# A change to a kernel

A Trainium2 kernel in Tile. Each change is traced through the code before it is run; then its result is given, and at the end why.

## The inputs

From the reference program:

~~~python
D_MODEL = 1024
BATCH = 1
SEQ = 256
DEPTH = 2
MLA_HEADS = 8
MLA_NOPE_DIM = 64
MLA_ROPE_DIM = 32
MLA_V_DIM = 64
MLA_Q_LORA = 256
MLA_KV_LORA = 128
ROPE_THETA = 10000.0
FOX_HEADS = 8
FOX_HEAD_DIM = 64
Q_BLOCK = 128
D_FF = 3584
N_EXPERTS = 8
TOP_K = 2
RMS_EPS = 1e-6
MLA_WIDTH = MLA_HEADS * MLA_V_DIM
FOX_WIDTH = FOX_HEADS * FOX_HEAD_DIM
MLA_QK_DIM = MLA_NOPE_DIM + MLA_ROPE_DIM
IN_WIDTHS = (MLA_Q_LORA, MLA_KV_LORA, MLA_ROPE_DIM, FOX_WIDTH, FOX_WIDTH, FOX_WIDTH, FOX_HEADS, D_MODEL, D_MODEL)
IN_COLS = sum(IN_WIDTHS)
N_DENSE = (DEPTH + 1) // 2
N_MOE = DEPTH // 2
kernel_name = "hybrid_mla_fox_gated_moe_adaln"
_drawn_inputs = setup_inputs
def setup_inputs(seed: int = 0) -> dict:
    key = jax.random.key(seed)
    ks = iter(jax.random.split(key, 40))
    def nrm(shape, scale):
        return jax.random.normal(next(ks), shape, jnp.float32) * scale
    def gain(shape):
        return 1.0 + nrm(shape, 0.02)
    x = nrm((BATCH, SEQ, D_MODEL), 1.0)
    c = nrm((BATCH, D_MODEL), 1.0)
    offsets = jax.random.randint(next(ks), (BATCH, 1), 0, 2048, dtype=jnp.int32)
    positions = offsets + jnp.arange(SEQ, dtype=jnp.int32)[None, :]
    return {
        "x": x,
        "c": c,
        "positions": positions,
        "ada_w": nrm((DEPTH, 2, D_MODEL, 3 * D_MODEL), 0.5 * D_MODEL ** -0.5),
        "ada_b": nrm((DEPTH, 2, 3 * D_MODEL), 0.02),
        "norm_mix_g": gain((DEPTH, D_MODEL)),
        "norm_ffn_g": gain((DEPTH, D_MODEL)),
        "w_in": nrm((DEPTH, D_MODEL, IN_COLS), D_MODEL ** -0.5),
        "b_forget": jax.random.uniform(next(ks), (DEPTH, FOX_HEADS), jnp.float32, 1.0, 4.0),
        "q_norm_g": gain((DEPTH, MLA_Q_LORA)),
        "w_uq": nrm((DEPTH, MLA_Q_LORA, MLA_HEADS * MLA_QK_DIM), MLA_Q_LORA ** -0.5),
        "kv_norm_g": gain((DEPTH, MLA_KV_LORA)),
        "w_ukv": nrm((DEPTH, MLA_KV_LORA, MLA_HEADS * (MLA_NOPE_DIM + MLA_V_DIM)), MLA_KV_LORA ** -0.5),
        "w_branch_mla": nrm((DEPTH, MLA_WIDTH, D_MODEL), MLA_WIDTH ** -0.5),
        "w_branch_fox": nrm((DEPTH, FOX_WIDTH, D_MODEL), FOX_WIDTH ** -0.5),
        "w_out": nrm((DEPTH, D_MODEL, D_MODEL), D_MODEL ** -0.5),
        "dense_w_gate": nrm((N_DENSE, D_MODEL, D_FF), D_MODEL ** -0.5),
        "dense_w_up": nrm((N_DENSE, D_MODEL, D_FF), D_MODEL ** -0.5),
        "dense_w_down": nrm((N_DENSE, D_FF, D_MODEL), D_FF ** -0.5),
        "moe_w_router": nrm((N_MOE, D_MODEL, N_EXPERTS), D_MODEL ** -0.5),
        "moe_w_gate": nrm((N_MOE, N_EXPERTS, D_MODEL, D_FF), D_MODEL ** -0.5),
        "moe_w_up": nrm((N_MOE, N_EXPERTS, D_MODEL, D_FF), D_MODEL ** -0.5),
        "moe_w_down": nrm((N_MOE, N_EXPERTS, D_FF, D_MODEL), D_FF ** -0.5),
        "final_norm_g": gain((D_MODEL,)),
    }
def setup_inputs(seed=0):
    import zlib
    import numpy as np
    out = dict(_drawn_inputs(seed))
    spreads = {}
    factors = {'norm_mix_g': 8.0,
     'norm_ffn_g': 3.563,
     'q_norm_g': 8.0,
     'kv_norm_g': 8.0,
     'final_norm_g': 2.908}
    for name, (base, spread) in spreads.items():
        noise = np.random.default_rng([zlib.crc32(name.encode()), seed]).standard_normal(out[name].shape)
        drawn = base * np.exp(spread * noise) if base else spread * noise
        out[name] = __import__('jax').numpy.asarray(drawn.astype(out[name].dtype))
    for name, factor in factors.items():
        out[name] = (out[name] * factor).astype(out[name].dtype)
    return out
~~~

## The kernel

This version passes the check below. Parts that the changes do not touch are left out, as marked.

~~~python
from contextlib import ExitStack
import concourse.bass as bass
import concourse.tile as tile
from concourse import mybir
from concourse._compat import with_exitstack
F32 = mybir.dt.float32
F32R = mybir.dt.float32r
BF16 = mybir.dt.bfloat16
I32 = mybir.dt.int32
AF = mybir.ActivationFunctionType
OP = mybir.AluOpType
AX = mybir.AxisListType
P = 128
D = 1024
KT = D // P
S = 256
NT = S // P
DEPTH = 2
H = 8
HD = 64
FF = 3584
NE = 8
EPS = 1e-6
NEG = -1e30
TWO_PI = 6.283185307179586
INV_FREQ = [1.0, 0.5623413324356079, 0.3162277638912201, 0.17782793939113617,
# ... lines 27 to 32 left out
MAGIC = 12582912.0
RAW_BUFS = 4
RAWX_BUFS = 3
HL_BUFS = 3
class Unit:
    def __init__(self, parts, zero=None):
        self.parts = parts
        self.zero = zero
class Work:
    def __init__(self, fn):
        self.fn = fn
@with_exitstack
def trunk(
    ctx: ExitStack,
    tc: tile.TileContext,
    x, c, positions, ada_w, ada_b, norm_mix_g, norm_ffn_g, w_in, b_forget,
# ... lines 49 to 52 left out
):
    nc = tc.nc
    PSUM = bass.MemoryType.PSUM
    cst = ctx.enter_context(tc.tile_pool(name="cst", bufs=1))
    wp = ctx.enter_context(tc.tile_pool(name="wp", bufs=1))
    sm = ctx.enter_context(tc.tile_pool(name="sm", bufs=2))
    ps = ctx.enter_context(tc.tile_pool(name="ps", bufs=1, space=PSUM))
    dr = ctx.enter_context(tc.tile_pool(name="dr", bufs=1, space=bass.MemoryType.DRAM))
    def pA():
        return ps.tile([P, 512], F32, tag="A", name="pA", bufs=4)
    def pB():
        return ps.tile([P, 512], F32, tag="B", name="pB", bufs=4)
    mm = nc.tensor.matmul
    act = nc.scalar.activation
    stt = nc.vector.scalar_tensor_tensor
    tt = nc.vector.tensor_tensor
    ts = nc.vector.tensor_scalar
    def bcast_rows(ap, n):
        return bass.AP(tensor=ap.tensor, offset=ap.offset, ap=[[0, P]] + [list(d) for d in ap.ap][-n:])
    class Stream:
        def __init__(self):
            self.chunks = []
            self.items = []
            self.nd = 0
            self.ni = 0
            self.out = []
            self.popped = 0
            self.deferred = []
            self.slots = [(wp, "raw", RAW_BUFS)] * RAW_BUFS
            self.turn = 0
            self.held = []
        def chunk(self, loads, items):
            ch = {"loads": loads, "tile": None}
            self.chunks.append(ch)
            for k, it in enumerate(items):
                self.items.append((ch, it, k == len(items) - 1))
        def dma(self):
            if self.nd >= len(self.chunks):
                return
            if self.nd == 3:
                nc.sync.dma_start(xs, x[0].rearrange("(t p) d -> p t d", p=P))
            ch = self.chunks[self.nd]
            self.nd += 1
            pool, tag, bufs = self.slots[self.turn % len(self.slots)]
            self.turn += 1
            t = pool.tile([P, 2048], F32, tag=tag, name="raw", bufs=bufs)
            ch["tile"] = t
            for dst, src in ch["loads"]:
                nc.sync.dma_start(dst(t), src)
        def prime(self):
            for _ in range(RAW_BUFS):
                self.dma()
        def widen(self, pool, n):
            k = self.turn % len(self.slots)
            self.slots = [(pool, "rawx", n)] * n + self.slots[k:] + self.slots[:k]
            self.turn = 0
            for _ in range(n):
                self.dma()
        def step(self):
            ch, it, last = self.items[self.ni]
            self.ni += 1
            raw = ch["tile"]
            if isinstance(it, Work):
                it.fn(raw)
            else:
                hi = wp.tile([P, 2048], F32R, tag="hi", name="hi", bufs=HL_BUFS)
                lo = wp.tile([P, 2048], F32R, tag="lo", name="lo", bufs=HL_BUFS)
                if it.zero is not None:
                    nc.gpsimd.memset(it.zero(hi).bitcast(F32), 0.0)
                    nc.gpsimd.memset(it.zero(lo).bitcast(F32), 0.0)
                for dst, src in it.parts:
                    act(dst(hi), src(raw), AF.Copy)
                for dst, src in it.parts:
                    tt(dst(lo), src(raw), dst(hi), op=OP.subtract)
                self.out.append((hi, lo))
            if last:
                self.dma()
        def run_deferred(self, force=False):
            rest = []
            for n, fn in self.deferred:
                if force or n <= 0:
                    fn()
                else:
                    rest.append((n - 1, fn))
            self.deferred = rest
        def defer(self, n, fn):
            self.deferred.append((n, fn))
        def hold(self, a, take):
            self.held.append([a, take, None])
        def late_pe(self):
            for h in self.held:
                h[2] = pA()
                mm(h[2], ones, h[0], start=True, stop=True)
        def late_dve(self):
            for a, take, p in self.held:
                take(p)
            self.held = []
        def pop(self):
            self.run_deferred()
            self.popped += 1
            while len(self.out) < self.popped + HL_BUFS - 1 and self.ni < len(self.items):
                self.step()
            return self.out[self.popped - 1]
    W = Stream()
    full = lambda n=2048: (lambda t: t[:, :n])
    grid = lambda n, k=KT, a=0, b=None: (
        lambda t: t[:, :k * n].rearrange("p (k f) -> p k f", f=n)[:, :, a:n if b is None else b])
    rows = lambda w: w.rearrange("(k p) f -> p k f", p=P)
    def chunk_ws(w, a, n=256):
        W.chunk([(grid(n, w.shape[0] // P), rows(w[:, a:a + n]))], [Unit([(full(w.shape[0] // P * n),) * 2])])
    def chunk_wm(w, a):
        for h in range(2):
            W.chunk([(grid(512, 4), rows(w[512 * h:512 * h + 512, a:a + 512]))], [Unit([(full(),) * 2])])
    def chunk_rows(w, r):
        for h in range(2):
            W.chunk([(grid(D, 2), rows(w[r + 256 * h:r + 256 * h + 256, :]))], [Unit([(full(),) * 2])])
    def chunk_in_a(l):
        chunk_ws(w_in[l], 0)
        raw_a = lambda a, b: grid(160, KT, a, b)
        raw_f = lambda t: t[:, KT * 160:KT * 168].rearrange("p (k f) -> p k f", f=8)
        dst = lambda a, b: grid(256, KT, a, b)
        parts = [(dst(0, 128), raw_a(0, 128)), (dst(128, 136), raw_f),
                 (dst(160, 176), raw_a(144, 160)), (dst(176, 192), raw_a(128, 144)),
                 (dst(192, 224), raw_a(128, 160)), (dst(224, 256), raw_a(128, 160))]
        W.chunk([(raw_a(0, 160), rows(w_in[l][:, 256:416])), (raw_f, rows(w_in[l][:, 1952:1960]))],
                [Unit(parts, zero=dst(136, 160))])
    def chunk_lora(l):
        raw_q = lambda a, b: (lambda t: t[:, :1536].rearrange("p (k h f) -> p k h f", k=2, h=H)[:, :, :, a:b])
        dst = lambda a, b: (lambda t: t[:].rearrange("p (k h f) -> p k h f", k=2, h=H)[:, :, :, a:b])
        W.chunk([(grid(768, 2), rows(w_uq[l]))],
                [Unit([(dst(0, 96), raw_q(0, 96)), (dst(96, 112), raw_q(80, 96)), (dst(112, 128), raw_q(64, 80))])])
        W.chunk([(full(1024), w_ukv[l])],
                [Unit([(lambda t, b=b: t[:, b * 512:b * 512 + 512].rearrange("p (h f) -> p h f", f=HD),
                        grid(P, H, b * HD, b * HD + HD)) for b in range(2)])])
    def chunk_ada(l, i, j, fn):
        for h in range(2):
            W.chunk([(grid(512, 4), rows(ada_w[l, i][512 * h:512 * h + 512, j * 512:j * 512 + 512]))],
                    [Work(lambda raw, h=h: fn(raw, h))])
    xp = ctx.enter_context(tc.tile_pool(name="xp", bufs=1))
    ini_cm = tc.tile_pool(name="ini", bufs=1)
    ini = ini_cm.__enter__()
    xs = ini.tile([P, NT, D], F32, name="xs")
    prm = ini.tile([P, P], F32, name="prm")
    prm2 = ini.tile([14, P], F32, name="prm2")
# ... lines 197 to 202 left out
    bfc = cst.tile([8, DEPTH], F32, name="bfc")
    nc.gpsimd.dma_start(bfc, b_forget.rearrange("l h -> h l"))
    posi = cst.tile([P, S], I32, name="posi")
    nc.gpsimd.dma_start(posi, bcast_rows(positions[0], 1))
    jp = cst.tile([P, P], I32, name="jp")
    nc.gpsimd.iota(jp, pattern=[[1, P]], base=0, channel_multiplier=-1)
    ident = cst.tile([P, P], F32, name="ident")
    ts(ident, jp, 0.0, None, op0=OP.is_equal)
    ones = cst.tile([P, P], F32, name="ones")
    nc.vector.memset(ones, 1.0)
    epsc = cst.tile([P, 1], F32, name="epsc")
    nc.vector.memset(epsc, EPS)
    mask3 = cst.tile([P, 3 * P], F32, name="mask3")
# ... lines 216 to 218 left out
    one8 = cst.tile([8, S], F32, name="one8")
    nc.vector.memset(one8, 1.0)
    invr = cst.tile([1, 8, 16], F32, name="invr")
    for j, v in enumerate(INV_FREQ):
        nc.gpsimd.memset(invr[:, :, j:j + 1], v)
    prmc = cst.tile([P, P], F32, name="prmc")
    prmc2 = cst.tile([P, 14], F32, name="prmc2")
# ... lines 226 to 229 left out
    sc = cst.tile([P, KT], F32, name="sc")
    act(sc, prmc2[:, 0:8], AF.Silu)
    nc.scalar.copy(prmc, pt[:, 0:128])
    mod = [[cst.tile([P, 24], F32, name=f"mod{l}{i}") for i in range(2)] for l in range(DEPTH)]
    gsc = [[cst.tile([P, KT], F32, name=f"gsc{l}{i}") for i in range(2)] for l in range(DEPTH)]
    gate_b = {}
    accs = {}
    def ada_acc(raw, h):
        w3 = grid(512, 4)(raw)
        if h == 0:
            accs[0] = sm.tile([P, 512], F32, tag="acc", name="acc")
        a = accs[0]
        for k in range(4):
            s_ = sc[:, 4 * h + k:4 * h + k + 1]
            if h == 0 and k == 0:
                ts(a, w3[:, k, :], s_, None, op0=OP.mult)
            else:
                stt(a, w3[:, k, :], s_, a, op0=OP.mult, op1=OP.add)
        return a
    def ada_cols(l, i, j, a):
        p = pA()
        mm(p, ones, a, start=True, stop=True)
        ada_take(l, i, j, p)
    def ada_take(l, i, j, p):
        for b in range(4):
            junk = sm.tile([P, P], F32, tag="junk", name="junk")
            stt(junk, p[:, b * P:b * P + P], 1.0, ident, op0=OP.mult, op1=OP.mult,
                accum_out=mod[l][i][:, 4 * j + b:4 * j + b + 1])
        s = slice(4 * j, 4 * j + 4)
        pb = 24 * (2 * l + i)
        tt(mod[l][i][:, s], mod[l][i][:, s], prmc[:, pb + 4 * j:pb + 4 * j + 4], op=OP.add)
        if j in (2, 3):
            g0 = (96 if i == 0 else 112) + 8 * l + 4 * (j - 2)
            stt(gsc[l][i][:, 4 * (j - 2):4 * (j - 2) + 4], mod[l][i][:, s], 1.0, prmc[:, g0:g0 + 4],
                op0=OP.add, op1=OP.mult)
    def ada_first(l, i, j):
        def fn(raw, h):
            if h == 0:
                ada_acc(raw, h)
                return
            p = pA()
            w3 = grid(512, 4)(raw)
            for k in range(4):
                mm(p, sc[:, 4 + k:5 + k].to_broadcast([P, P]), w3[:, k, :], start=(k == 0), stop=False)
            mm(p, ones, accs[0], start=False, stop=True)
            ada_take(l, i, j, p)
        return fn
    def ada_fn(l, i, j, n=2):
        def fn(raw, h):
            a = ada_acc(raw, h)
            if h == 1 and n is None:
                W.hold(a, lambda p: ada_take(l, i, j, p))
            elif h == 1:
                W.defer(n, lambda: ada_cols(l, i, j, a))
        return fn
    def ada_bcast_fn(l, i, j):
        def fn(raw, h):
            a = ada_acc(raw, h)
            def take(p):
                o = (j - 4) * 512
                tt(gate_b["g"][:, o:o + 512], p, gate_b["b"][:, o:o + 512], op=OP.add)
            if h == 1:
                W.hold(a, take)
        return fn
    for j in (2, 0, 3, 1):
        chunk_ada(0, 0, j, ada_first(0, 0, j))
    for l in range(DEPTH):
        early = [(0, 0, 4), (0, 0, 5), (0, 1, 2), (0, 1, 3), (0, 1, 0), (0, 1, 1)] if l == 0 else []
        def some():
            if early:
                e = early.pop(0)
                chunk_ada(*e, ada_fn(*e))
        chunk_in_a(l)
        chunk_ws(w_in[l], 416)
# ... lines 304 to 343 left out
    trig = cst.tile([P, 3, S], F32, name="trig")
    sgn = cst.tile([P, 1], F32, name="sgn")
# ... lines 346 to 350 left out
    invc = cst.tile([P, 1], F32, name="invc")
    nc.vector.tensor_copy(invc, pt[:, 0:1])
    def rope_tables(pool):
        ang = pool.tile([P, S], F32, tag="yh0", name="ang")
        kk = pool.tile([P, S], F32, tag="yl0", name="kk")
# ... lines 356 to 365 left out
        tt(kk, kk, kk, op=OP.mult)
# ... lines 367 to 370 left out
    xT = xp.tile([P, KT, S], F32, tag="xT", name="xT")
# ... lines 372 to 379 left out
    hl_cm = tc.tile_pool(name="hl", bufs=1, reuse_waits="tile")
    hl = hl_cm.__enter__()
    class Sums:
        def __init__(self, direct):
            self.direct = direct
            self.t = None
            self.rest = []
        def add(self, k):
            sq = sm.tile([P, S], F32, tag="sq", name="sq", bufs=3)
            act(sq, xT[:, k, :], AF.Square)
            if k in self.direct:
                self.part(sq, k == self.direct[0], False)
            elif self.t is None:
                self.t = sq
            else:
                n = sm.tile([P, S], F32, tag="ssum", name="ssum", bufs=2)
                nc.gpsimd.tensor_tensor(n, self.t, sq, op=OP.add)
                self.t = n
        def part(self, sq, first, last):
            if first:
                self.p = pB()
            for t in range(NT):
                mm(self.p[:, 2 * t:2 * t + 2], sq[:, t * P:t * P + P], ones[:, 0:2], start=first and t == 0,
                   stop=last and t == NT - 1, skip_group_check=True)
    def norm_of(sums, between=None):
        sums.part(sums.t, not sums.direct, True)
        p = sums.p
        if between is not None:
            between()
        v = sm.tile([P, NT], F32, tag="nv", name="nv")
        y = sm.tile([P, NT], F32, tag="ny", name="ny")
        yi = sm.tile([P, NT], I32, tag="nyi", name="nyi")
        a = sm.tile([P, NT], F32, tag="na", name="na")
        ts(v, p[:, 0:4:2], 1.0 / D, EPS, op0=OP.mult, op1=OP.add)
        ts(yi, v[:].bitcast(I32), 1, None, op0=OP.logical_shift_right)
        ts(yi, yi, -1.0, float(0x5f3759df), op0=OP.mult, op1=OP.add)
        cur = yi[:].bitcast(F32)
        for _ in range(3):
            tt(a, cur, cur, op=OP.mult)
            stt(a, a, -0.5, v, op0=OP.mult, op1=OP.mult)
            stt(y, a, 1.5, cur, op0=OP.add, op1=OP.mult)
            cur = y
        dg = sm.tile([P, NT * P], F32, tag="dg", name="dg", bufs=1)
        for t in range(NT):
            ts(dg[:, t * P:t * P + P], ident, y[:, t:t + 1], None, op0=OP.mult)
        mm(p[:, S:2 * S], ones, dg, start=True, stop=True)
        return y, p[:, S:2 * S]
    def rms_of(pool, pss, spans):
        w = spans[-1][1]
        v = pool.tile([P, 512], F32, tag="t1", name="rmv", bufs=1)
        r = pool.tile([P, 512], F32, tag="t0", name="rms", bufs=1)
        y = sm.tile([P, 512], F32, tag="acc", name="rmy")
# ... lines 432 to 435 left out
        tt(y[:, :w], r[:, :w], r[:, :w], op=OP.mult)
        stt(y[:, :w], y[:, :w], -0.5, v[:, :w], op0=OP.mult, op1=OP.mult)
        stt(r[:, :w], y[:, :w], 1.5, r[:, :w], op0=OP.add, op1=OP.mult)
        return r
    def modulate(l, i, pss):
        _, r = norm_of(pss, W.late_pe) if isinstance(pss, Sums) else pss
        hh = hl.tile([P, KT, S], F32R, tag="hh", name="hh")
        hL = hl.tile([P, KT, S], F32R, tag="hl", name="hL")
        for k in range(KT):
            u = sm.tile([P, S], F32, tag="u", name="u", bufs=2)
            stt(u, xT[:, k, :], gsc[l][i][:, k:k + 1], r, op0=OP.mult, op1=OP.mult)
            act(hh[:, k, :], u, AF.Identity, bias=mod[l][i][:, k:k + 1])
            stt(hL[:, k, :], u, mod[l][i][:, k:k + 1], hh[:, k, :], op0=OP.add, op1=OP.subtract)
        W.late_dve()
        return hh, hL
    def ws3(o, wh, wl, xh, xl, start, stop, **kw):
        mm(o, wh, xh, start=start, stop=False, **kw)
        mm(o, wh, xl, start=False, stop=False, **kw)
        mm(o, wl, xh, start=False, stop=stop, **kw)
    def wm3(o, wh, wl, xh, xl, start, stop):
        mm(o, xh, wh, start=start, stop=False)
        mm(o, xh, wl, start=False, stop=False)
        mm(o, xl, wh, start=False, stop=stop)
    def unit_ws(o, u, xh, xl, kts=KT, n=256, m0=0):
        h3 = u[0][:, :kts * n].rearrange("p (k f) -> p k f", f=n)
        l3 = u[1][:, :kts * n].rearrange("p (k f) -> p k f", f=n)
        for m in range(2):
            f = slice((m0 + m) * P, (m0 + m) * P + P)
            for k in range(kts):
                ws3(o[:, m * S:m * S + S], h3[:, k, f], l3[:, k, f], xh[:, k, :], xl[:, k, :], k == 0, k == kts - 1)
    def mixer(l, pss, router=None):
        with tc.tile_pool(name=f"me{l}", bufs=1, reuse_waits="tile") as me, \
                tc.tile_pool(name=f"mx{l}", bufs=1, reuse_waits="tile") as mx, \
                tc.tile_pool(name=f"mw{l}", bufs=2, reuse_waits="tile") as mw:
            hh, hL = modulate(l, 0, pss)
            u0 = W.pop()
            u1 = W.pop()
            p0, p1 = pA(), pA()
            for k in range(KT):
                for pp, u in ((p0, u0), (p1, u1)):
                    h3 = u[0][:].rearrange("p (k f) -> p k f", f=256)
                    l3 = u[1][:].rearrange("p (k f) -> p k f", f=256)
                    for m in range(2):
                        f = slice(m * P, m * P + P)
                        ws3(pp[:, m * S:m * S + S], h3[:, k, f], l3[:, k, f], hh[:, k, :], hL[:, k, :],
                            k == 0 and m == 0, k == KT - 1 and m == 1, skip_group_check=True)
            if l == 0:
                rope_tables(mx)
            lq = mx.tile([P, 3, S], F32, tag="yh1", name="lq")
            act(lq[:, 0:2, :], p0, AF.Square)
            act(lq[:, 2, :], p1[:, 0:S], AF.Square)
            kr = mx.tile([P, 3, S], F32, tag="yl1", name="kr")
# ... lines 488 to 491 left out
            fz = me.tile([P, 4, S], F32, tag="vf", name="fz")
# ... lines 493 to 499 left out
            dcum = dr.tile([8, S], F32, name=f"dcum{l}")
            nc.gpsimd.dma_start(dcum, ncum)
            ncb = me.tile([P, H, S], F32, tag="ncb", name="ncb")
            nc.gpsimd.dma_start(ncb, dcum[:].rearrange("(o h) t -> o h t", o=1).to_broadcast([P, H, S]))
            fqT = me.tile([P, 4, S], F32, tag="fq", name="fqT")
            fkT = me.tile([P, 4, S], F32, tag="fk", name="fkT")
            def f_proj(dst, half, scale):
                p = pA()
                unit_ws(p, W.pop(), hh, hL)
                act(dst[:, 2 * half:2 * half + 2, :], p, AF.Copy, scale=scale)
# ... lines 510 to 516 left out
            lh = mx.tile([P, 3, S], F32R, tag="yh0", name="lh")
            ll = mx.tile([P, 3, S], F32R, tag="yl0", name="ll")
# ... lines 519 to 525 left out
            kT = mx.tile([P, H, S], F32, tag="kT", name="kT")
# ... lines 527 to 530 left out
            ncc = mx.tile([P, NT, 8], F32, tag="ncc", name="ncc")
# ... lines 532 to 534 left out
            qT = mx.tile([P, H, S], F32, tag="qT", name="qT")
# ... lines 536 to 558 left out
            vm = me.tile([P, NT, 512], F32, tag="vm", name="vm")
            vf = me.tile([P, NT, 512], F32, tag="vf", name="vf")
# ... lines 561 to 565 left out
            def d_table(h):
                dm = mw.tile([P, 3 * P], F32, tag="dm", name="dm")
                nc.gpsimd.tensor_scalar(dm[:, 0:P], ncb[:, h, 0:P], ncc[:, 0, h:h + 1], None, op0=OP.subtract)
                nc.gpsimd.tensor_scalar(dm[:, P:], ncb[:, h, :], ncc[:, 1, h:h + 1], None, op0=OP.subtract)
                nc.gpsimd.tensor_tensor(dm, dm, mask3, op=OP.add)
                return dm
            yh = {b: mx.tile([P, 4, S], F32R, tag=f"yh{b}", name="yh") for b in range(2)}
            yl = {b: mx.tile([P, 4, S], F32R, tag=f"yl{b}", name="yl") for b in range(2)}
            sg = {}
            st = {}
            def att_s(i):
# ... lines 577 to 587 left out
                pr_ = mw.tile([P, 3 * P], F32, tag="pr", name="pr", bufs=3)
                mx_ = mw.tile([P, 8], F32, tag="mx", name="mx", bufs=3)
# ... lines 590 to 600 left out
            def att_t(i):
                pr_ = st[i]
                p = pB()
                for a in range(3):
                    nc.tensor.transpose(p[:, a * P:a * P + P], pr_[:, a * P:a * P + P], ident)
                pt_ = mw.tile([P, 3 * P], F32, tag="pt", name="pt", bufs=2)
                nc.scalar.copy(pt_, p[:, 0:3 * P])
                st[i] = pt_
# ... lines 609 to 623 left out
            def filler():
                pv = [pA() for _ in range(NT)]
                for half in range(2):
                    u = W.pop()
                    for t in range(NT):
                        for k in range(4):
                            kk2 = 4 * half + k
                            wm3(pv[t], u[0][:, k * 512:k * 512 + 512], u[1][:, k * 512:k * 512 + 512],
                                hh[:, kk2, t * P:t * P + P], hL[:, kk2, t * P:t * P + P], kk2 == 0, kk2 == KT - 1)
                    if half == 1:
                        for t in range(NT):
                            nc.scalar.copy(vf[:, t, :], pv[t])
                    yield
                for g in range(8):
                    p = pA()
                    unit_ws(p, W.pop(), hh, hL)
                    if g % 4 == 0:
                        sg[g // 4] = mx.tile([P, KT, S], F32, tag=("qT", "kT")[g // 4], name="sg")
                    nc.scalar.copy(sg[g // 4][:, 2 * (g % 4):2 * (g % 4) + 2, :], p)
                    yield
            fill = filler()
# ... lines 645 to 656 left out
            for _ in fill:
                pass
            act(sg[0], sg[0], AF.Sigmoid)
            act(sg[1], sg[1], AF.Sigmoid)
            mh = hl.tile([P, KT, S], F32R, tag="hh", name="mh")
            ml = hl.tile([P, KT, S], F32R, tag="hl", name="ml")
            for half in range(2):
                pp = []
                for b in range(2):
                    u = W.pop()
                    for g in range(2):
                        p = pA()
                        unit_ws(p, u, yh[b], yl[b], kts=4, n=512, m0=2 * g)
                        pp.append(p)
                for g in range(2):
                    m = 4 * half + 2 * g
                    t0 = mw.tile([P, 2, S], F32, tag="t0", name="t0", bufs=1)
                    t1 = mw.tile([P, 2, S], F32, tag="t1", name="t1", bufs=1)
# ... lines 675 to 691 left out
    def dense(pss):
        with tc.tile_pool(name="ff", bufs=2, reuse_waits="tile") as fp:
            hh, hL = modulate(0, 1, pss)
            yp = [pB() for _ in range(4)]
            def down(prev, u, first, last):
                ah, al = prev
                h3 = u[0][:].rearrange("p (a f) -> p a f", f=D)
                l3 = u[1][:].rearrange("p (a f) -> p a f", f=D)
                for a in range(2):
                    for m in range(KT):
                        o = yp[m // 2][:, (m % 2) * S:(m % 2) * S + S]
                        f = slice(m * P, m * P + P)
                        ws3(o, h3[:, a, f], l3[:, a, f], ah[:, a, :], al[:, a, :],
                            first and a == 0 and m % 2 == 0, last and a == 1 and m % 2 == 1, skip_group_check=True)
            q = []
            nd = 0
            for i in range(14):
                pg, pu = pA(), pA()
                unit_ws(pg, W.pop(), hh, hL)
                sl = fp.tile([P, 512], F32, tag="sl", name="sl")
                act(sl, pg, AF.Silu)
                unit_ws(pu, W.pop(), hh, hL)
                tt(sl, sl, pu, op=OP.mult)
                ah = fp.tile([P, 2, S], F32R, tag="ah", name="ah", bufs=4)
                al = fp.tile([P, 2, S], F32R, tag="al", name="al", bufs=4)
                sl3 = sl[:].rearrange("p (a s) -> p a s", a=2)
                act(ah, sl3, AF.Copy)
                tt(al, sl3, ah, op=OP.subtract)
                q.append((ah, al))
                if (i >= 2 and i % 2 == 0) or i == 13:
                    for _ in range(2):
                        down(q.pop(0), W.pop(), nd == 0, nd == 13)
                        nd += 1
            pss2 = Sums((1, 3, 5, 7))
            for m in range(KT):
                stt(xT[:, m, :], yp[m // 2][:, (m % 2) * S:(m % 2) * S + S], mod[0][1][:, 16 + m:17 + m], xT[:, m, :],
                    op0=OP.mult, op1=OP.add)
                pss2.add(m)
            return pss2
    def moe(l, pss):
        with tc.tile_pool(name="ma", bufs=1, reuse_waits="tile") as ma, \
                tc.tile_pool(name="rx", bufs=1, reuse_waits="tile") as rx, \
                tc.tile_pool(name="mo", bufs=1, reuse_waits="tile") as mo, \
                tc.tile_pool(name="mv", bufs=2, reuse_waits="tile") as mv:
            W.widen(rx, RAWX_BUFS)
            rc, r = norm_of(pss, W.late_pe)
            lgs = sm.tile([P, S], F32, tag="acc", name="lgs")
# ... lines 739 to 743 left out
            tb = mo.tile([P, NE], F32, tag="tb", name="tb")
# ... lines 745 to 747 left out
            L = mo.tile([P, NT, NE], F32, tag="L", name="L")
# ... lines 749 to 751 left out
            hT = ma.tile([P, KT, S], F32, tag="hT", name="hT")
            for k in range(KT):
                u = sm.tile([P, S], F32, tag="u", name="u", bufs=2)
# ... lines 755 to 757 left out
            h1 = mo.tile([P, NT, D], F32R, tag="h1", name="h1")
            h2 = mo.tile([P, NT, D], F32R, tag="h2", name="h2")
# ... lines 760 to 767 left out
            acc = ma.tile([P, NT, D], F32, tag="hT", name="acc")
# ... lines 769 to 773 left out
            x2 = xp.tile([P, NT, D], F32, tag="xT", name="x2")
# ... lines 775 to 777 left out
            XG = {}
            OHM = {}
            def onehot(e):
                oh = mv.tile([P, NT, 2 * P], F32R, tag="oh", name="oh")
                for t in range(NT):
                    for a in range(2):
                        ts(oh[:, t, a * P:a * P + P], slot, rank[:, t, e + a:e + a + 1], None, op0=OP.is_equal)
                OHM[e] = oh
            def gather(e):
                oh = OHM[e]
                xh = mv.tile([P, KT, 2 * P], F32R, tag="xh", name="xh", bufs=1)
                xl = mv.tile([P, KT, 2 * P], F32R, tag="xl", name="xl", bufs=1)
                XG[e] = (xh, xl)
                for g in range(4):
                    p = pA()
                    for a in range(2):
                        k = 2 * g + a
                        n = 0
                        for t in range(NT):
                            for hp in (h1, h2):
                                mm(p[:, a * S:a * S + S], hp[:, t, k * P:k * P + P], oh[:, t, :],
                                   start=(n == 0), stop=(n == 3))
                                n += 1
                    act(xh[:, 2 * g:2 * g + 2, :], p, AF.Copy)
                    tt(xl[:, 2 * g:2 * g + 2, :], p[:].rearrange("p (a s) -> p a s", a=2), xh[:, 2 * g:2 * g + 2, :],
                       op=OP.subtract)
            OHT = {}
            def onehot_t(e):
                oh = OHM[e - e % 2]
                a = e % 2
                p = pB()
                for t in range(NT):
                    mm(p[:, 0:S], oh[:, t, a * P:a * P + P], idr[:, P - t * P:P - t * P + S],
                       start=(t == 0), stop=(t == NT - 1))
                o = mv.tile([P, S], F32R, tag="oht", name="oht")
                act(o, p[:, 0:S], AF.Copy)
                OHT[e] = o
            def scatter(e, yh, yl):
                o = OHT.pop(e)
                for t in range(NT):
                    for g in range(2):
                        f = slice(g * 512, g * 512 + 512)
                        p = pB()
                        mm(p, o[:, t * P:t * P + P], yh[:, f], start=True, stop=False)
                        mm(p, o[:, t * P:t * P + P], yl[:, f], start=False, stop=True)
                        if e == 0:
                            ts(acc[:, t, f], p, comb[:, t, e:e + 1], None, op0=OP.mult)
                        else:
                            stt(acc[:, t, f], p, comb[:, t, e:e + 1], acc[:, t, f], op0=OP.mult, op1=OP.add)
            tasks = []
            Y = {}
            def proj(p, e):
                xh, xl = XG[e - e % 2]
                o = (e % 2) * P
                for half in range(2):
                    u = W.pop()
                    for k in range(4):
                        kk2 = 4 * half + k
                        wm3(p, u[0][:, k * 512:k * 512 + 512], u[1][:, k * 512:k * 512 + 512],
                            xh[:, kk2, o:o + P], xl[:, kk2, o:o + P], kk2 == 0, kk2 == KT - 1)
            def trans(a):
                p = pB()
                for k in range(4):
                    nc.tensor.transpose(p[:, k * P:k * P + P], a[:, k * P:k * P + P], ident)
                ah = mv.tile([P, 4, P], F32R, tag="ath", name="ath")
                al = mv.tile([P, 4, P], F32R, tag="atl", name="atl")
                act(ah, p, AF.Copy)
                tt(al, p[:].rearrange("p (a s) -> p a s", a=4), ah, op=OP.subtract)
                return ah, al
            def down(e, j, at):
# ... lines 848 to 850 left out
                for half in range(2):
                    u = W.pop()
                    for k in range(2):
                        f = 2 * half + k
                        for g in range(2):
                            w0 = k * D + g * 512
                            wm3(Y[e][g], u[0][:, w0:w0 + 512], u[1][:, w0:w0 + 512], ah[:, f, :], al[:, f, :],
                                j == 0 and f == 0, j == 6 and f == 3)
                if j == 6:
                    yh = ma.tile([P, D], F32R, tag="yh", name="yh")
                    yl = ma.tile([P, D], F32R, tag="yl", name="yl")
                    for g in range(2):
                        f = slice(g * 512, g * 512 + 512)
                        act(yh[:, f], Y[e][g], AF.Copy)
                        tt(yl[:, f], Y[e][g], yh[:, f], op=OP.subtract)
                    Y[e] = (yh, yl)
            onehot(0)
            gather(0)
            prev = None
            for e in range(NE):
                for j in range(7):
                    pg = pA()
                    proj(pg, e)
                    at = None
                    if prev is not None:
                        at = trans(prev[2])
                    sl = sm.tile([P, 512], F32, tag="acc", name="sl")
# ... lines 878 to 886 left out
                    prev = (e, j, sl)
                    if j == 0 and e > 0:
                        onehot_t(e - 1)
                    if j == 1 and e > 0:
                        scatter(e - 1, *Y.pop(e - 1))
            at = trans(prev[2])
            onehot_t(NE - 1)
            down(prev[0], prev[1], at)
            scatter(NE - 1, *Y.pop(NE - 1))
            overflow(ma, mo, mv, h1, h2, acc)
            gfin = mv.tile([P, D], F32, tag="xh", name="gfin", bufs=1)
            nc.scalar.dma_start(gfin, bcast_rows(final_norm_g, 1))
            fs = mo.tile([P, 4], F32, tag="fs", name="fs")
            for t in range(NT):
                tt(acc[:, t, :], acc[:, t, :], gate_b["g"], op=OP.mult)
                tt(acc[:, t, :], acc[:, t, :], x2[:, t, :], op=OP.add)
                act(x2[:, t, :], acc[:, t, :], AF.Square, accum_out=fs[:, t:t + 1])
            act(fs[:, 2:4], fs[:, 0:2], AF.Sqrt, bias=epsc, scale=1.0 / D)
            nc.vector.reciprocal(fs[:, 2:4], fs[:, 2:4])
            for t in range(NT):
                stt(acc[:, t, :], acc[:, t, :], fs[:, 2 + t:3 + t], gfin, op0=OP.mult, op1=OP.mult)
                nc.sync.dma_start(out[0, t * P:t * P + P, :], acc[:, t, :])
    rank = cst.tile([P, NT, NE], F32, name="rank")
    comb = cst.tile([P, NT, NE], F32, name="comb")
    ovf = cst.tile([1, 1], I32, name="ovf")
    slot = cst.tile([P, P], F32, name="slot")
    nc.gpsimd.iota(slot, pattern=[[1, P]], base=0, channel_multiplier=0, allow_small_or_imprecise_dtypes=True)
    eio = cst.tile([P, NT, NE], F32, name="eio")
    nc.gpsimd.iota(eio, pattern=[[0, NT], [1, NE]], base=0, channel_multiplier=0,
                   allow_small_or_imprecise_dtypes=True)
    idr = cst.tile([P, 3 * P], F32R, name="idr")
    nc.gpsimd.memset(idr[:].bitcast(F32), 0.0)
    nc.scalar.activation(idr[:, P:2 * P], ident, AF.Copy)
    tri = cst.tile([P, P], BF16, name="tri")
    ts(tri, jp, 0.0, None, op0=OP.is_gt)
    onb = cst.tile([P, P], BF16, name="onb")
    nc.vector.memset(onb, 1.0)
    wr = cst.tile([P, KT, NE], F32, name="wr")
    nc.scalar.dma_start(wr, moe_w_router[0].rearrange("(k p) e -> p k e", p=P))
    gate_b["g"] = cst.tile([P, D], F32, name="gateb")
    gate_b["b"] = gate_b["g"]
    nc.scalar.dma_start(gate_b["g"], bcast_rows(ada_b[1, 1, 2 * D:3 * D], 1))
    def routing(mo, L):
        tag = lambda n: mo.tile([P, NT, NE], F32, tag=n, name=n)
        m = mo.tile([P, NT, 4], F32, tag="rm", name="rm")
# ... lines 932 to 952 left out
        msk = mo.tile([P, NT, NE], BF16, tag="msk", name="msk")
        tt(msk, sel[0], sel[1], op=OP.add)
# ... lines 955 to 962 left out
        tt(comb, sel[0], bc(2), op=OP.mult)
        a = tag("rd")
        tt(a, sel[1], bc(3), op=OP.mult)
        tt(comb, comb, a, op=OP.add)
        ts(a, msk, -1000.0, 1000.0, op0=OP.mult, op1=OP.add)
        tt(rank, a, p[:, 0:16].rearrange("p (t e) -> p t e", t=NT), op=OP.add)
    def overflow(ma, mo, mv, h1, h2, acc):
        cnt = nc.values_load(ovf[0:1, 0:1], min_val=0, max_val=S)
        with tc.If(cnt > P):
            with tc.For_i(0, NE, 1) as i:
# ... lines 973 to 975 left out
                def weights(src, k):
                    t = wp.tile([P, 2048], F32, tag="raw", name="raw", bufs=RAW_BUFS)
                    nc.sync.dma_start(t[:].rearrange("p (k f) -> p k f", k=k), rows(src))
                    hi = wp.tile([P, 2048], F32R, tag="hi", name="hi", bufs=HL_BUFS)
                    lo = wp.tile([P, 2048], F32R, tag="lo", name="lo", bufs=HL_BUFS)
                    act(hi, t, AF.Copy)
                    tt(lo, t, hi, op=OP.subtract)
                    return hi, lo
                oh = mv.tile([P, NT, 2 * P], F32R, tag="oh", name="oh")
                rk = mo.tile([P, NT], F32, tag="rk", name="rk")
# ... lines 986 to 988 left out
                xh = mv.tile([P, KT, 2 * P], F32R, tag="xh", name="xh", bufs=1)
                xl = mv.tile([P, KT, 2 * P], F32R, tag="xl", name="xl", bufs=1)
# ... lines 991 to 1002 left out
                oht = mv.tile([P, S], F32R, tag="oht", name="oht")
                act(oht, p[:, 0:S], AF.Copy)
                y = [pB() for _ in range(2)]
                for j in range(7):
# ... lines 1007 to 1016 left out
                    sl = sm.tile([P, 512], F32, tag="acc", name="sl")
# ... lines 1018 to 1022 left out
                    ah = mv.tile([P, 4, P], F32R, tag="ath", name="ath")
                    al = mv.tile([P, 4, P], F32R, tag="atl", name="atl")
# ... lines 1025 to 1035 left out
                yh = ma.tile([P, D], F32R, tag="yh", name="yh")
                yl = ma.tile([P, D], F32R, tag="yl", name="yl")
# ... lines 1038 to 1041 left out
                for t in range(NT):
                    for g in range(2):
                        f = slice(g * 512, g * 512 + 512)
                        p = pB()
                        mm(p, oht[:, t * P:t * P + P], yh[:, f], start=True, stop=False)
                        mm(p, oht[:, t * P:t * P + P], yl[:, f], start=False, stop=True)
                        stt(acc[:, t, f], p, comb[:, t, 0:1], acc[:, t, f], op0=OP.mult, op1=OP.add)
                for tab in (rank, comb):
                    mvd = mo.tile([P, NT, NE], F32, tag="mvd", name="mvd")
# ... lines 1051 to 1056 left out
    for _ in range(8):
        W.step()
    pss = mixer(0, pss)
    pss = dense(pss)
    rl = []
    def router(k):
        if k == 0:
            rl.append(pB())
        u = sm.tile([P, S], F32, tag="u", name="u", bufs=2)
        ts(u, xT[:, k, :], gsc[1][1][:, k:k + 1], None, op0=OP.mult)
        mm(rl[0][0:8, 0:S], wr[:, k, :], u, start=(k == 0), stop=(k == KT - 1))
    pss = mixer(1, pss, router)
    hl_cm.__exit__(None, None, None)
    moe(1, pss)
_INS = ['x', 'c', 'positions', 'ada_w', 'ada_b', 'norm_mix_g', 'norm_ffn_g', 'w_in', 'b_forget', 'q_norm_g', 'w_uq',
        'kv_norm_g', 'w_ukv', 'w_branch_mla', 'w_branch_fox', 'w_out', 'dense_w_gate', 'dense_w_up', 'dense_w_down',
        'moe_w_router', 'moe_w_gate', 'moe_w_up', 'moe_w_down', 'final_norm_g']
_OUTS = [((1, 256, 1024), 'float32')]
def kernel(**inputs):
    import numpy as _np
    import concourse.bacc as _bacc
    import concourse.tile as _tile
    from concourse import mybir as _mybir
    from concourse.bass_utils import run_bass_kernel_spmd as _run
    nc = _bacc.Bacc("TRN2", target_bir_lowering=False, num_devices=1)
    arrays, args = {}, []
    for name in _INS:
        a = _np.ascontiguousarray(inputs[name])
        arrays[f"in_{name}_dram"] = a
        args.append(nc.dram_tensor(f"in_{name}_dram", a.shape, _mybir.dt.from_np(a.dtype), kind="ExternalInput").ap())
    for i, (shape, dtype) in enumerate(_OUTS):
        dt = _mybir.dt.from_np(_np.dtype(dtype))
        args.append(nc.dram_tensor(f"out_{i}_dram", shape, dt, kind="ExternalOutput").ap())
# ... lines 1090 to 1095 left out
~~~

## The check

Each version is built for the chip and then run in the instruction-level simulator with its race detector on. The run must end, and the outputs must be finite and agree with the reference within bounds. A version can fail by a data race, a semaphore race, a deadlock, NaN or inf, wrong values, a read of memory that it has not written, or a refusal by the build. The simulator fills memory that was never written with NaN and refuses most reads of bytes that still belong to an earlier tile. Tile gives a tile its slot at its first write; tiles of one tag take their slots in the order in which the code first writes them, while other ready work may be reordered; a deadlock over slots is found when the kernel is built.

## Change 1, to the kernel above

~~~diff
--- before.py
+++ after.py
@@ -33,7 +33,12 @@
 MAGIC = 12582912.0
 RAW_BUFS = 4
 RAWX_BUFS = 3
+GK = 1
 HL_BUFS = 3
+DBG = None
+def dbg(name, ap):
+    if DBG is not None:
+        DBG(name, ap)
 class Unit:
     def __init__(self, parts, zero=None):
         self.parts = parts
@@ -81,6 +86,7 @@
             self.slots = [(wp, "raw", RAW_BUFS)] * RAW_BUFS
             self.turn = 0
             self.held = []
+            self.gates = []
         def chunk(self, loads, items):
             ch = {"loads": loads, "tile": None}
             self.chunks.append(ch)
@@ -89,7 +95,7 @@
         def dma(self):
             if self.nd >= len(self.chunks):
                 return
-            if self.nd == 3:
+            if self.nd == 0:
                 nc.sync.dma_start(xs, x[0].rearrange("(t p) d -> p t d", p=P))
             ch = self.chunks[self.nd]
             self.nd += 1
@@ -109,6 +115,11 @@
             for _ in range(n):
                 self.dma()
         def step(self):
+            with ExitStack() as order:
+                for ins in self.gates:
+                    order.enter_context(tc.issue_after(ins))
+                self.step_()
+        def step_(self):
             ch, it, last = self.items[self.ni]
             self.ni += 1
             raw = ch["tile"]
@@ -137,14 +148,14 @@
             self.deferred = rest
         def defer(self, n, fn):
             self.deferred.append((n, fn))
-        def hold(self, a, take):
-            self.held.append([a, take, None])
+        def hold(self, a, take, prod):
+            self.held.append([a, take, None, prod])
         def late_pe(self):
             for h in self.held:
                 h[2] = pA()
-                mm(h[2], ones, h[0], start=True, stop=True)
+                h[3](h[2], h[0])
         def late_dve(self):
-            for a, take, p in self.held:
+            for a, take, p, _ in self.held:
                 take(p)
             self.held = []
         def pop(self):
@@ -246,18 +257,18 @@
             else:
                 stt(a, w3[:, k, :], s_, a, op0=OP.mult, op1=OP.add)
         return a
+    def ada_sum(p, a, start=True):
+        for b in range(4):
+            mm(p[:, b:b + 1], a[:, b * P:b * P + P], ones[:, 0:1], start=start and b == 0, stop=b == 3,
+               skip_group_check=True)
     def ada_cols(l, i, j, a):
         p = pA()
-        mm(p, ones, a, start=True, stop=True)
+        ada_sum(p, a)
         ada_take(l, i, j, p)
     def ada_take(l, i, j, p):
-        for b in range(4):
-            junk = sm.tile([P, P], F32, tag="junk", name="junk")
-            stt(junk, p[:, b * P:b * P + P], 1.0, ident, op0=OP.mult, op1=OP.mult,
-                accum_out=mod[l][i][:, 4 * j + b:4 * j + b + 1])
         s = slice(4 * j, 4 * j + 4)
         pb = 24 * (2 * l + i)
-        tt(mod[l][i][:, s], mod[l][i][:, s], prmc[:, pb + 4 * j:pb + 4 * j + 4], op=OP.add)
+        tt(mod[l][i][:, s], p[:, 0:4], prmc[:, pb + 4 * j:pb + 4 * j + 4], op=OP.add)
         if j in (2, 3):
             g0 = (96 if i == 0 else 112) + 8 * l + 4 * (j - 2)
             stt(gsc[l][i][:, 4 * (j - 2):4 * (j - 2) + 4], mod[l][i][:, s], 1.0, prmc[:, g0:g0 + 4],
@@ -270,15 +281,17 @@
             p = pA()
             w3 = grid(512, 4)(raw)
             for k in range(4):
-                mm(p, sc[:, 4 + k:5 + k].to_broadcast([P, P]), w3[:, k, :], start=(k == 0), stop=False)
-            mm(p, ones, accs[0], start=False, stop=True)
+                for b in range(4):
+                    mm(p[:, b:b + 1], w3[:, k, b * P:b * P + P], sc[:, 4 + k:5 + k], start=(k == 0 and b == 0),
+                       stop=False, skip_group_check=True)
+            ada_sum(p, accs[0], start=False)
             ada_take(l, i, j, p)
         return fn
     def ada_fn(l, i, j, n=2):
         def fn(raw, h):
             a = ada_acc(raw, h)
             if h == 1 and n is None:
-                W.hold(a, lambda p: ada_take(l, i, j, p))
+                W.hold(a, lambda p: ada_take(l, i, j, p), ada_sum)
             elif h == 1:
                 W.defer(n, lambda: ada_cols(l, i, j, a))
         return fn
@@ -289,9 +302,9 @@
                 o = (j - 4) * 512
                 tt(gate_b["g"][:, o:o + 512], p, gate_b["b"][:, o:o + 512], op=OP.add)
             if h == 1:
-                W.hold(a, take)
+                W.hold(a, take, lambda p, a_: mm(p, ones, a_, start=True, stop=True))
         return fn
-    for j in (2, 0, 3, 1):
+    for j in (2, 0):
         chunk_ada(0, 0, j, ada_first(0, 0, j))
     for l in range(DEPTH):
         early = [(0, 0, 4), (0, 0, 5), (0, 1, 2), (0, 1, 3), (0, 1, 0), (0, 1, 1)] if l == 0 else []
@@ -300,6 +313,9 @@
                 e = early.pop(0)
                 chunk_ada(*e, ada_fn(*e))
         chunk_in_a(l)
+        if l == 0:
+            for j in (3, 1):
+                chunk_ada(0, 0, j, ada_first(0, 0, j))
         chunk_ws(w_in[l], 416)
         some()
         chunk_ws(w_in[l], 672)
@@ -444,8 +460,10 @@
         for k in range(KT):
             u = sm.tile([P, S], F32, tag="u", name="u", bufs=2)
             stt(u, xT[:, k, :], gsc[l][i][:, k:k + 1], r, op0=OP.mult, op1=OP.mult)
-            act(hh[:, k, :], u, AF.Identity, bias=mod[l][i][:, k:k + 1])
-            stt(hL[:, k, :], u, mod[l][i][:, k:k + 1], hh[:, k, :], op0=OP.add, op1=OP.subtract)
+            a = act(hh[:, k, :], u, AF.Identity, bias=mod[l][i][:, k:k + 1])
+            v = stt(hL[:, k, :], u, mod[l][i][:, k:k + 1], hh[:, k, :], op0=OP.add, op1=OP.subtract)
+            if k == GK:
+                W.gates = [a.ins, v.ins]
         W.late_dve()
         return hh, hL
     def ws3(o, wh, wl, xh, xl, start, stop, **kw):
@@ -468,6 +486,8 @@
                 tc.tile_pool(name=f"mx{l}", bufs=1, reuse_waits="tile") as mx, \
                 tc.tile_pool(name=f"mw{l}", bufs=2, reuse_waits="tile") as mw:
             hh, hL = modulate(l, 0, pss)
+            dbg(f"hh{l}", hh)
+            dbg(f"hL{l}", hL)
             u0 = W.pop()
             u1 = W.pop()
             p0, p1 = pA(), pA()
@@ -641,6 +661,13 @@
                         sg[g // 4] = mx.tile([P, KT, S], F32, tag=("qT", "kT")[g // 4], name="sg")
                     nc.scalar.copy(sg[g // 4][:, 2 * (g % 4):2 * (g % 4) + 2, :], p)
                     yield
+            if l == 0:
+                dbg("qT", qT)
+                dbg("kT", kT)
+                dbg("vm", vm)
+                dbg("ncc", ncc)
+                dbg("fqT", fqT)
+                dbg("ncb", ncb)
             fill = filler()
             n_att = 2 * H
             done = 0
@@ -658,6 +685,10 @@
                 pass
             act(sg[0], sg[0], AF.Sigmoid)
             act(sg[1], sg[1], AF.Sigmoid)
+            if l == 0:
+                for b in range(2):
+                    dbg(f"yh{b}", yh[b])
+                    dbg(f"sg{b}", sg[b])
             mh = hl.tile([P, KT, S], F32R, tag="hh", name="mh")
             ml = hl.tile([P, KT, S], F32R, tag="hl", name="ml")
             for half in range(2):
@@ -864,8 +895,15 @@
                         act(yh[:, f], Y[e][g], AF.Copy)
                         tt(yl[:, f], Y[e][g], yh[:, f], op=OP.subtract)
                     Y[e] = (yh, yl)
+            dbg("rank", rank)
+            dbg("comb", comb)
+            dbg("L", L)
+            dbg("hT", hT)
             onehot(0)
             gather(0)
+            dbg("xh", XG[0][0])
+            dbg("xl", XG[0][1])
+            dbg("oh", OHM[0])
             prev = None
             for e in range(NE):
                 for j in range(7):
@@ -896,6 +934,9 @@
             overflow(ma, mo, mv, h1, h2, acc)
             gfin = mv.tile([P, D], F32, tag="xh", name="gfin", bufs=1)
             nc.scalar.dma_start(gfin, bcast_rows(final_norm_g, 1))
+            dbg("acc", acc)
+            dbg("x2", x2)
+            dbg("gb", gate_b["g"])
             fs = mo.tile([P, 4], F32, tag="fs", name="fs")
             for t in range(NT):
                 tt(acc[:, t, :], acc[:, t, :], gate_b["g"], op=OP.mult)
@@ -1054,10 +1095,15 @@
     for k in range(KT):
         pss.add(k)
     pss = norm_of(pss)
-    for _ in range(8):
+    for _ in range(10):
         W.step()
+    dbg("xT0", xT)
+    dbg("mod00", mod[0][0][:, 0:16])
+    dbg("gsc00", gsc[0][0])
     pss = mixer(0, pss)
+    dbg("xT1", xT)
     pss = dense(pss)
+    dbg("xT2", xT)
     rl = []
     def router(k):
         if k == 0:
@@ -1066,6 +1112,7 @@
         ts(u, xT[:, k, :], gsc[1][1][:, k:k + 1], None, op0=OP.mult)
         mm(rl[0][0:8, 0:S], wr[:, k, :], u, start=(k == 0), stop=(k == KT - 1))
     pss = mixer(1, pss, router)
+    dbg("xT3", xT)
     hl_cm.__exit__(None, None, None)
     moe(1, pss)
 _INS = ['x', 'c', 'positions', 'ada_w', 'ada_b', 'norm_mix_g', 'norm_ffn_g', 'w_in', 'b_forget', 'q_norm_g', 'w_uq',
~~~

### Trace

1. The hunks, in order.
 - Constants: adds `GK = 1`, and `dbg`, which calls nothing while `DBG = None`.
 - `Stream.__init__`: adds `self.gates`.
 - `dma`: the `xs` load moves from `nd == 3` to `nd == 0`.
 - `step`: becomes a wrapper that enters `tc.issue_after(ins)` for each gate, then calls `step_`.
 - `hold`, `late_pe`, `late_dve`: a held entry now has four fields, the last a producer.
 - `ada_sum`: new. Four one-column matmuls go into columns 0..3 of a tag A bank.
 - `ada_take`: the tag `junk` and the diagonal pick go; `p[:, 0:4]` is read directly.
 - `ada_first`: swaps stationary and moving operands, with one-column outputs.
 - `ada_fn`, `ada_bcast_fn`: pass producers to `hold`.
 - Chunk order: j = 3, 1 of (0,0) move behind `chunk_in_a(0)`.
 - `modulate`: records two instructions at `k == GK`.
 - Main body: 8 steps become 10. The remaining additions are `dbg` calls.

2. `xs` load. `prime` makes four `dma` calls, with nd = 0, 1, 2, 3, so both the old and the new place lie within the first four calls. `xs` is created before `prime` can use it in the old order as well: nd = 3 belongs to the same loop. The load still runs exactly once, because `self.nd` only grows.

3. Arithmetic of `ada_sum`. The call `mm(p[:, b:b + 1], a[:, b * P:b * P + P], ones[:, 0:1], ...)` has a stationary operand of 128 by 128, a moving operand of 128 by 1 and an output of 128 by 1. With `lhsT.T @ rhs`, as the Trainium skill's TensorE page states, output row m is the sum over partitions of `a[:, 128b + m]`. The old path placed that sum in every row and kept the diagonal, element (m, 128b + m). The two agree. All operands are F32 in SBUF and the output is F32 in PSUM, at a 4-byte-aligned column.

4. PSUM flags. Does one start for four columns lose anything? At b = 0, start clears the bits of the 2 KiB bank and writes column 0. At b = 1, 2, 3 there is no start; the bits of columns 1, 2, 3 are clear, so each overwrites. The skill's PSUM page gives that behaviour for disjoint columns. The outputs cover all 128 partitions, so no quadrant is partly written. No stale value from the bank's earlier tenant is added.

5. Flags in `ada_first`. At k = 0, b = 0 the start clears the bank; b = 1..3 overwrite. At k = 1, columns 0..3 have their bits set and accumulate; k = 3 does the same. Then `ada_sum(p, accs[0], start=False)` gives `start and b == 0` = False on all four, so it adds the half held in `accs[0]`. Rows: the h == 0 chunk holds k-tiles 0..3 through `sc[:, 4 * h + k]`, and h == 1 uses `sc[:, 4 + k:5 + k]`, tiles 4..7. Total: 8 tiles, each once. Starting again at k = 1 would have wiped columns, but `start=(k == 0 and b == 0)` prevents it.

6. Could a non-start column be issued before the start one? The b = 0 and b = 1 matmuls of a group read slices of the same tile, `a` or `raw`, and the same `sc` or `ones`. They become ready together and are written in that order. Matmuls start and complete in program order on PE. In `ada_first` the columns of k = 0 wait on `raw` and `sc`, and `accs[0]` enters only at the end. Within k = 0 no operand makes a later column ready ahead of column 0; the later matmuls, those on `accs[0]` included, follow by the queue order that Tile gives two TensorE instructions on one bank of a tile.

7. `ada_take`. `tt(mod[l][i][:, s], p[:, 0:4], prmc[...])` has shapes 128 by 4 throughout, with one PSUM input and one SBUF input, which VectorE allows. All four columns are written before it. `mod` used to be filled by `accum_out`; now this instruction is its first writer, and the `gsc` line reads it afterwards.

8. Held entries. `hold(a, take, prod)` has two callers, `ada_fn` with `ada_sum` and `ada_bcast_fn` with a full 512-column lambda. `h[3](h[2], h[0])` calls `ada_sum(p, a)` with start at its default of True. The gate `take` reads all of `p`, and its producer writes all 512 columns. `late_dve` unpacks four fields. Nothing reads columns that only the short producer left unwritten.

9. Chunk order and step count. Items are now: j = 2 (2), j = 0 (2), `chunk_in_a(0)` (2 units), j = 3 (2), j = 1 (2). Ten steps consume exactly these. `self.out` then holds 2 of the 3 `hi`/`lo` slots. In `mixer(0)`, pop 1 runs until `len(out)` is 3: one step, the 416 chunk. Pop 2 needs 4: two ada items, then the 672 chunk. Units come out in the old order, so `u0` and `u1` are still the first two chunks. The fourth `hi` waits for the matmuls on `u0`; those depend on `hh`, `hL`, `u0` and `u1`, none of which needs the fourth slot.
 `gsc[0][0]` and `mod[0][0]` columns 0..15 need j = 0..3, all finished before `modulate(0, 0, ...)`.
 `accs[0]` is set at h = 0 and used at the next item, h = 1; no unit stands between the two halves of one j.

10. Gates. Can `issue_after` close a cycle? The gate instructions are `a` and `v` at k = 1 of the latest `modulate`. Only steps traced after that `modulate` receive edges, and the page on dependencies puts them only on the gate's own engine, ScalarE or VectorE. So the DMA in `step_` and the gpsimd memsets get none. For a cycle, the gate would have to wait on a later step. It needs `u`, `gsc`, `mod`, `r` and a slot of tag `hh` or `hl`. That slot frees after readers of the former `hh`/`mh`, whose units were popped in the preceding stage; the next units already popped ahead were traced before. Every new edge runs forward in the code's order. `moe` calls no `modulate`, so its steps carry mixer 1's gates, long since traced. `overflow` uses `weights` and not `W.step`, so no gated instruction lies in the loop.

11. A leftover: the unit steps of the ten run before the first gate, with `self.gates` empty, so an empty `ExitStack` is entered. No name is missing: `step_` is a method and `ExitStack` is imported.

12. `dbg` arguments are evaluated even when idle. `qT`, `kT`, `vm`, `ncc`, `fqT` and `ncb` are assigned above the call in `mixer`; `sg[b]` is filled at g = 0 and g = 4; `XG[0]` and `OHM[0]` follow `gather(0)`. `hT` is named after `acc`, a tile of the same tag, is created, but naming makes no access. `mod[0][0][:, 0:16]` is only a view.

13. Omitted parts (`rms_of`, `routing`, `overflow`, `att_s`, `att_v`, `down`, `rope_tables`, `kernel`) are partly unseen; no printed change reaches into their operands.

14. Weighing. No fault followed from any step. The riskiest new access is the four-column group with a single start; `start=start and b == 0` together with the disjoint columns closes it. Next is the gating, closed by its forward direction. What remains is small: the builder's treatment of `a.ins` and of one-column F32 matmuls. The forecast is a pass.

Verdict before the run: it passes the check (chance of passing: 90 in 100).

### Result

The version passed the check.

## Why change 1 passed

A near version read memory that it had not written, or went out of bounds:

~~~text
RuntimeError: Attempt to read data for sbuf tensor gsc00_132 (id: 25) accessed memory that's uninitialized
~~~

From that version to this one:

~~~diff
--- before.py
+++ after.py
@@ -1096,5 +1096,5 @@
         pss.add(k)
     pss = norm_of(pss)
-    for _ in range(4):
+    for _ in range(10):
         W.step()
     dbg("xT0", xT)
~~~

The place most easily broken is the count of eager steps before `mixer(0, pss)`. The change moves `chunk_ada(0, 0, j, ...)` for j = 3 and 1 behind `chunk_in_a(0)`, which puts two units between the pairs. `modulate(0, 0, ...)` reads `gsc[l][i][:, k:k + 1]` for k = 0..7. Only `ada_take` with j = 2 (columns 0..3) and j = 3 (columns 4..7) writes `gsc`. The bias columns 0..7 of `mod` come from j = 0 and j = 1.

The items are 2 for j = 2, 2 for j = 0, 2 units, 2 for j = 3 and 2 for j = 1: ten, and `for _ in range(10)` traces them all before the reads.

The near version differs only by `range(4)`, which stops after j = 0. The j = 3 write is then traced by a later `W.pop()`, after `modulate`, so no dependency can put it ahead of the read. The message names `gsc00_132` as uninitialized. It gives no column; the first unwritten one is likely column 4, read at k = 4. The earlier kernel was protected by its order (2, 0, 3, 1) with no unit between, so 8 steps sufficed.

The deciding rule is in the code and the message: a value must be written, in the order of the code, before it is read.

On a chip. No chip run of this version is shown, and a pass in the simulator leaves that open.

The trace in hindsight. The forecast was right. Step 9 decided it: it counts the ten items and closes `gsc[0][0]` and `mod[0][0]` through j = 0..3.

Step 12's "`sg[b]` is filled at g = 0 and g = 4" is false: the tiles are created there, and four copies each, g = 0..3 and g = 4..7, fill them. The conclusion stands.

Step 2 rests partly on left-out lines, since the call of `prime` is not printed; step 10's statement that `moe` calls no `modulate` rests on its printed lines. Step 14 named the four-column group and then the gating as the riskiest and did not list the step count, which is where the near version failed.

The pass settles, in the simulator, its doubts about `a.ins` and one-column F32 matmuls.

To carry over. When a change reorders queued work that a fixed number of eager steps must complete, recount the queue items up to the last producer and check every column read next against that count.
